# A change to a kernel

A Trainium2 kernel in Tile for eight cores. Each change is traced through the code before it is run; then its result is given, and at the end why.

## The inputs

From the reference program:

~~~python
D_MODEL = 1024
BATCH = 1
SEQ = 512
DEPTH = 1
CHUNK = 64
GMLP_GROUPS = 8
GMLP_GROUP_DIM = 64
GMLP_WIDTH = GMLP_GROUPS * GMLP_GROUP_DIM
GMLP_BLOCK = 128
DIFF_HEADS = 8
DIFF_QK_DIM = 64
DIFF_V_DIM = 2 * DIFF_QK_DIM
DIFF_QK_WIDTH = DIFF_HEADS * 2 * DIFF_QK_DIM
DIFF_WIDTH = DIFF_HEADS * DIFF_V_DIM
Q_BLOCK = 128
N_GROUPS = 4
EXPERTS_PER_GROUP = 8
N_EXPERTS = N_GROUPS * EXPERTS_PER_GROUP
EXPERT_TOPK = 2
EXPERT_HIDDEN = 512
DISPATCH_BLOCK = 256
ALPHA = (2.0 * DEPTH) ** 0.25
BETA = (8.0 * DEPTH) ** -0.25
LN_EPS = 1e-5
RMS_EPS = 1e-5
OFF_U = 0
OFF_V = OFF_U + GMLP_WIDTH
OFF_Q = OFF_V + GMLP_WIDTH
OFF_K = OFF_Q + DIFF_QK_WIDTH
OFF_VAL = OFF_K + DIFF_QK_WIDTH
OFF_GA = OFF_VAL + DIFF_WIDTH
OFF_GB = OFF_GA + D_MODEL
IN_WIDTH = OFF_GB + D_MODEL
kernel_name = 'hybrid_gmlp_diffattn_hmoe_deepnorm'
~~~

The reference program's inputs, by name, type and shape, before any split over the cores:

~~~text
x: bfloat16 [1, 512, 1024]
w_in: bfloat16 [1, 1024, 6144]
b_in: bfloat16 [1, 6144]
sg_ln_g: bfloat16 [1, 512]
sg_ln_b: bfloat16 [1, 512]
sg_w: bfloat16 [1, 8, 128, 128]
sg_b: bfloat16 [1, 8, 128]
w_branch_a: bfloat16 [1, 512, 1024]
lam_q1: bfloat16 [1, 64]
lam_k1: bfloat16 [1, 64]
lam_q2: bfloat16 [1, 64]
lam_k2: bfloat16 [1, 64]
subln_g: bfloat16 [1, 128]
w_branch_b: bfloat16 [1, 1024, 1024]
w_out: bfloat16 [1, 1024, 1024]
ln1_g: bfloat16 [1, 1024]
ln1_b: bfloat16 [1, 1024]
w_group: bfloat16 [1, 1024, 4]
b_group: bfloat16 [1, 4]
w_expert: bfloat16 [1, 1024, 32]
b_expert: bfloat16 [1, 32]
w_gate: bfloat16 [1, 32, 1024, 512]
w_up: bfloat16 [1, 32, 1024, 512]
w_down: bfloat16 [1, 32, 512, 1024]
ln2_g: bfloat16 [1, 1024]
ln2_b: bfloat16 [1, 1024]
~~~

## The kernel

This version passes the check below.

~~~python
import math
from contextlib import ExitStack
import numpy as np
import concourse.bass as bass
import concourse.tile as tile
from concourse import mybir
BF = mybir.dt.bfloat16
F32 = mybir.dt.float32
AF = mybir.ActivationFunctionType
OP = mybir.AluOpType
AX = mybir.AxisListType
GROUPS = [list(range(8))]
ALPHA = 2.0 ** 0.25
ALL8 = ("core_a", "core_b", "hbm")
CAP = 64
def input_shard_spec():
    return {
        "sg_ln_g": (None, ALL8),
        "sg_ln_b": (None, ALL8),
        "sg_w": (None, ALL8, None, None),
        "sg_b": (None, ALL8, None),
        "w_gate": (None, ALL8, None, None),
        "w_up": (None, ALL8, None, None),
        "w_down": (None, ALL8, None, None),
    }
def _split(v):
    import ml_dtypes
    hi = float(np.float32(v).astype(ml_dtypes.bfloat16))
    return hi, float(np.float32(v - hi).astype(ml_dtypes.bfloat16))
def _consts():
    p = np.arange(128)
    ident = np.eye(128, dtype=np.float32)
    upper = (p[:, None] < p[None, :]).astype(np.float32)
    sel = np.zeros((128, 4, 64), np.float32)
    for q in range(4):
        sel[p, q, q * 16 + p % 16] = 1.0
    iota = np.tile(np.arange(1, 65, dtype=np.float32), (128, 1))
    sel2 = np.zeros((128, 128), np.float32)
    sel2[0, 0:64] = 1.0
    sel2[1, 64:128] = 1.0
    cb = np.concatenate([upper, sel.reshape(128, 256), iota, sel2], axis=1)
    half = (p[:, None] % 64 == p[None, :] % 64).astype(np.float32) * 0.5
    diag = np.zeros((8, 128, 128), np.float32)
    alibi = np.zeros((8, 2, 512), np.float32)
    kk = np.arange(512)
    for h in range(8):
        slope = 2.0 ** -(h + 1)
        d = np.where(p[None, :] > p[:, None], -2.0 * slope * (p[None, :] - p[:, None]), 0.0)
        diag[h] = np.where(p[None, :] // 64 > p[:, None] // 64, -1e30, d)
        alibi[h, 0] = slope * 64 * (kk // 64)
        alibi[h, 1] = slope * (kk % 64)
    return ident, cb, half, diag, alibi
def kernel(tc, ins, outs):
    nc = tc.nc
    import ml_dtypes
    id_np, cb_np, half_np, diag_np, alibi_np = _consts()
    bf = ml_dtypes.bfloat16
    cb_d = nc.inline_tensor(cb_np.astype(bf), name="cb")
    id_d = nc.inline_tensor(id_np.astype(bf), name="idm")
    half_d = nc.inline_tensor(half_np.astype(np.float32), name="halfm")
    diag_d = nc.inline_tensor(diag_np.astype(bf), name="diagm")
    alibi_d = nc.inline_tensor(alibi_np.astype(bf), name="alibim")
    x, w_in, b_in = ins["x"], ins["w_in"], ins["b_in"]
    dep = mybir.DependencyInfo(mybir.DependencyClass.Sync, mybir.DependencyReason.DATA)
    with tc.sbuf_pool(name="sb", bufs=1) as sb, tc.sbuf_pool(name="wk", bufs=2) as wk, tc.psum_pool(
        name="ps", bufs=1
    ) as ps:
        def gbank(name):
            return ps.tile([128, 512], F32, name=name, tag="g", bufs=6)
        def tbank(name):
            return ps.tile([128, 1024], BF, name=name, tag="tp", bufs=2)
        ident = sb.tile([128, 128], BF, name="ident")
        xt = sb.tile([128, 4, 1024], BF, name="xt", tag="sA")
        x2 = x[0].rearrange("(i p) d -> p i d", p=128)
        for i in range(4):
            nc.sync.dma_start(out=xt[:, i, :], in_=x2[:, i, :])
        nc.scalar.dma_start(out=ident[:], in_=id_d[:, :])
        ident = ident[:]
        ones = sb.tile([128, 128], BF, name="ones")
        nc.vector.memset(ones[:], 1.0)
        ones = ones[:]
        actw = sb.tile([128, 2], F32, name="actw")
        nc.scalar.activation(actw[:, 0:1], ones[:, 0:1], AF.Gelu)
        pid = nc.sync.partition_id()
        apid = nc.scalar.partition_id()
        gpid = nc.gpsimd.partition_id()
        wgt = sb.tile([128, 8, 256], BF, name="wgt", tag="sD")
        wqk = sb.tile([128, 8, 2, 128], BF, name="wqk", tag="sE")
        wvv = sb.tile([128, 8, 192], BF, name="wvv", tag="sF")
        wu = sb.tile([128, 8, 128], BF, name="wu", tag="sG")
        win = w_in[0].rearrange("(k p) c -> p k c", p=128)
        win_qk = w_in[0][:, 1024:3072].rearrange("(k p) (j c) -> p k j c", p=128, j=2)
        nc.sync.dma_start(out=wvv[:, :, 128:192], in_=win[:, :, bass.ds(512 + pid * 64, 64)])
        nc.sync.dma_start(out=wvv[:, :, 0:128], in_=win[:, :, bass.ds(3072 + pid * 128, 128)])
        nc.sync.dma_start(out=wu[:, :, 0:64], in_=win[:, :, bass.ds(pid * 64, 64)])
        for j in range(2):
            nc.sync.dma_start(out=wqk[:, :, j, :], in_=win_qk[:, :, j, bass.ds(pid * 128, 128)])
        nc.sync.dma_start(out=wgt[:], in_=win[:, :, bass.ds(4096 + pid * 256, 256)])
        brow = sb.tile([1, 832], BF, name="brow")
        b2 = b_in[:, :]
        nc.scalar.dma_start(out=brow[:, 0:256], in_=b2[:, bass.ds(4096 + apid * 256, 256)])
        b3 = b2[:, 1024:4096].rearrange("a (j c) -> a j c", j=3)
        nc.scalar.dma_start(
            out=brow[:, 256:640].rearrange("a (j c) -> a j c", j=3), in_=b3[:, :, bass.ds(apid * 128, 128)]
        )
        nc.scalar.dma_start(out=brow[:, 640:704], in_=b2[:, bass.ds(512 + apid * 64, 64)])
        nc.scalar.dma_start(out=brow[:, 704:768], in_=b2[:, bass.ds(apid * 64, 64)])
        qT = [sb.tile([66, 512], BF, name=f"qT{c}") for c in range(2)]
        kT = [sb.tile([66, 512], BF, name=f"kT{c}") for c in range(2)]
        for c in range(2):
            nc.gpsimd.memset(qT[c][64:66, :], 1.0)
            nc.gpsimd.dma_start(out=kT[c][64:66, :], in_=alibi_d[bass.ds(gpid, 1), :, :].rearrange("a p c -> (a p) c"))
        rows = sb.tile([1, 704], BF, name="rows")
        roff = {}
        off = 0
        for n, ap in (
            ("lam_q1", ins["lam_q1"][:, :]), ("lam_k1", ins["lam_k1"][:, :]),
            ("lam_q2", ins["lam_q2"][:, :]), ("lam_k2", ins["lam_k2"][:, :]),
            ("sg_ln_g", ins["sg_ln_g"][:, :]), ("sg_ln_b", ins["sg_ln_b"][:, :]),
            ("sg_b", ins["sg_b"][0]), ("subln_g", ins["subln_g"][:, :]),
            ("b_group", ins["b_group"][:, :]), ("b_expert", ins["b_expert"][:, :]),
        ):
            w = ap.shape[1]
            eng = nc.sync if n in ("sg_b", "b_group", "b_expert") else nc.gpsimd
            eng.dma_start(out=rows[:, off : off + w], in_=ap)
            roff[n] = (off, off + w)
            off += w
        def row(a, b=None):
            return rows[:, roff[a][0] : roff[b or a][1]]
        sgw = sb.tile([128, 128], BF, name="sgw")
        nc.sync.dma_start(out=sgw[:], in_=ins["sg_w"][0, 0])
        diag = sb.tile([128, 128], BF, name="diag")
        nc.sync.dma_start(out=diag[:], in_=diag_d[bass.ds(pid, 1), :, :].rearrange("a p c -> (a p) c"))
        wa = sb.tile([128, 4, 1024], BF, name="wa", tag="sC")
        wb = sb.tile([128, 8, 1024], BF, name="wb", tag="sH")
        wo = sb.tile([128, 8, 1024], BF, name="wo", tag="sI")
        cb = sb.tile([128, 576], BF, name="cbt")
        upper, iota1, sel2 = cb[:, 0:128], cb[:, 384:448], cb[0:2, 448:576]
        lnr = sb.tile([2, 4, 512], BF, name="lnr", tag="sL")
        xs = sb.tile([128, 512], BF, name="xs")
        wr = sb.tile([128, 8, 36], BF, name="wr")
        halfm = sb.tile([128, 128], F32, name="halfmt")
        DEPTH = 6
        queue = []
        def load(out, in_):
            d = nc.sync.dma_start(out=out, in_=in_)
            if len(queue) >= DEPTH:
                tc.add_manual_dep(d.ins, queue[-DEPTH].ins.name, dep, reason="order")
            queue.append(d)
        LN = ("ln1_g", "ln1_b", "ln2_g", "ln2_b")
        for j in range(4):
            load(out=wa[:, j, :], in_=ins["w_branch_a"][0][j * 128 : j * 128 + 128, :])
        nc.sync.dma_start(out=cb[:], in_=cb_d[:, :])
        for j, n in enumerate(LN):
            nc.sync.dma_start(out=lnr[:, j, :], in_=ins[n][0].rearrange("(h c) -> h c", h=2))
        for hf in range(2):
            nc.sync.dma_start(
                out=xs[hf * 64 : hf * 64 + 64, :], in_=x[0][bass.ds(pid * 64, 64), hf * 512 : hf * 512 + 512]
            )
        for t, n in ((wb, "w_branch_b"), (wo, "w_out")):
            for j in range(16):
                k, c = j // 2, slice(j % 2 * 512, j % 2 * 512 + 512)
                load(out=t[:, k, c], in_=ins[n][0][k * 128 : k * 128 + 128, c])
        nc.sync.dma_start(out=wr[:, :, 0:4], in_=ins["w_group"][0].rearrange("(k p) c -> p k c", p=128))
        nc.sync.dma_start(out=wr[:, :, 4:36], in_=ins["w_expert"][0].rearrange("(k p) c -> p k c", p=128))
        nc.sync.dma_start(out=halfm[:], in_=half_d[:, :])
        wg_t = [sb.tile([128, 8, 512], BF, name=f"wg{e}") for e in range(4)]
        wu_t = [sb.tile([128, 8, 512], BF, name=f"wu{e}") for e in range(2)]
        wd_t = [sb.tile([128, 4, 1024], BF, name=f"wd{e}") for e in range(2)]
        def load_k(t, n, e):
            for k in range(8):
                load(out=t[:, k, :], in_=ins[n][0, e, k * 128 : k * 128 + 128, :])
        def load_n(t, e, n):
            c = slice(n * 512, n * 512 + 512)
            for k in range(4):
                load(out=t[:, k, c], in_=ins["w_down"][0, e, k * 128 : k * 128 + 128, c])
        for e in range(2):
            load_k(wg_t[e], "w_gate", e)
            load_k(wu_t[e], "w_up", e)
        for e in range(2, 4):
            load_k(wg_t[e], "w_gate", e)
        sta = sb.tile([128, 8, 8], F32, name="sta")
        tgr = sb.tile([128, 8, 2, 64], BF, name="tgr")
        sgr = sb.tile([128, 8, 64], BF, name="sgr")
        otr = sb.tile([128, 8, 64], BF, name="otr")
        stack = ExitStack()
        cc = stack.enter_context(
            tc.collective(replica_groups=GROUPS, shared_outs=[sta[:], tgr[:], sgr[:], otr[:]], sems=4)
        )
        mhalf = sb.tile([128, 4], F32, name="mhalf")
        nc.vector.memset(mhalf[:], -0.5)
        epsr = sb.tile([128, 2], F32, name="epsr")
        nc.vector.memset(epsr[:, 0:1], 0.0)
        nc.vector.memset(epsr[:, 1:2], 1e-5)
        lam_init = 0.8 - 0.6 * math.exp(0.0)
        def warm(n, data, gate=None):
            bank = gbank("warm")
            for j in range(n):
                mm = nc.tensor.matmul(bank[:, 0 : data.shape[1]], ones, data, start=True, stop=True)
                if j == 0 and gate is not None:
                    tc.add_manual_dep(mm.ins, gate.ins.name, dep, reason="order")
        warm(22, ones)
        xT = sb.tile([128, 8, 512], BF, name="xT", tag="sB")
        for i in range(4):
            tp = tbank(f"xtp{i}")
            for k in range(8):
                nc.tensor.transpose(tp[:, k * 128 : k * 128 + 128], xt[:, i, k * 128 : k * 128 + 128], ident)
            tpv = tp[:].rearrange("p (k t) -> p k t", k=8)
            x_ins = nc.vector.tensor_copy(out=xT[:, 0:4, i * 128 : i * 128 + 128], in_=tpv[:, 0:4, :])
            nc.scalar.copy(out=xT[:, 4:8, i * 128 : i * 128 + 128], in_=tpv[:, 4:8, :])
        val = sb.tile([128, 4, 128], BF, name="val")
        vg = sb.tile([128, 4, 64], F32, name="vg")
        def vals(i2):
            g = gbank(f"vv{i2}")
            for i in (2 * i2, 2 * i2 + 1):
                dst = g[:, (i % 2) * 192 : (i % 2) * 192 + 192]
                for k in range(8):
                    nc.tensor.matmul(
                        dst, xT[:, k, i * 128 : i * 128 + 128], wvv[:, k, :], start=k == 0, stop=False
                    )
                nc.tensor.matmul(dst, ones[0:1, :], brow[:, 512:704], start=False, stop=True)
            gv = g[:, 0:384].rearrange("p (i c) -> p i c", i=2)
            nc.scalar.activation(vg[:, 2 * i2 : 2 * i2 + 2, :], gv[:, :, 128:192], AF.Gelu)
            nc.vector.tensor_copy(out=val[:, 2 * i2 : 2 * i2 + 2, :], in_=gv[:, :, 0:128])
        vals(0)
        vals(1)
        with tc.issue_after(x_ins.ins):
            nc.vector.tensor_copy(out=brow[:, 768:832], in_=brow[:, 704:768])
            nc.vector.tensor_copy(out=wu[:, :, 64:128], in_=wu[:, :, 0:64])
        bcp = gbank("bcp")
        for j, off in enumerate((0, 128, 256, 384, 704)):
            nc.tensor.matmul(bcp[:, j : j + 1], brow[:, off : off + 128], ones[0:1, 0:1], start=True, stop=True)
        bcol = sb.tile([128, 5], F32, name="bcol")
        nc.vector.tensor_copy(out=bcol[:], in_=bcp[:, 0:5])
        bsc = sb.tile([128, 4], F32, name="bsc")
        nc.vector.tensor_scalar(out=bsc[:, 0:2], in0=bcol[:, 0:2], scalar1=0.5, scalar2=None, op0=OP.mult)
        nc.vector.tensor_scalar(out=bsc[:, 2:3], in0=bcol[:, 2:3], scalar1=0.125, scalar2=None, op0=OP.mult)
        gu = gbank("gu")
        for k in range(8):
            nc.tensor.matmul(gu[:], wu[:, k, :], xT[:, k, :], start=k == 0, stop=k == 7)
        uT = sb.tile([128, 512], BF, name="uT")
        u_ins = nc.scalar.activation(uT[:], gu[:], AF.Gelu, bias=bcol[:, 4:5])
        mis = gbank("mis")
        nc.tensor.matmul(mis[:, 0:1], row("subln_g"), ones[0:1, 0:1], start=True, stop=True)
        nc.tensor.matmul(mis[:, 128:256], ones[0:1, :], row("sg_ln_g", "sg_ln_b"), start=True, stop=True)
        lng = sb.tile([128, 2, 64], F32, name="lng")
        nc.scalar.copy(out=lng[:].rearrange("p a c -> p (a c)"), in_=mis[:, 128:256])
        st = sb.tile([128, 2, 4], F32, name="st")
        vsq = sb.tile([128, 4, 64], F32, name="vsq")
        nc.vector.tensor_reduce(out=st[:, 0, :], in_=vg[:], axis=AX.X, op=OP.add)
        nc.gpsimd.tensor_tensor(out=vsq[:], in0=vg[:], in1=vg[:], op=OP.mult)
        nc.vector.tensor_reduce(out=st[:, 1, :], in_=vsq[:], axis=AX.X, op=OP.add)
        inc = cc.remote_dma_broadcast_einops(
            sta[:], st[:].rearrange("p a b -> p (a b)"), remote_sem=cc.sems[0], repeat="R p f -> S p R f"
        )
        cc.wait_inc(cc.sems[0], inc, acquire=[sta[:]])
        lp = sb.tile([1, 2, 64], F32, name="lp")
        lv = row("lam_q1", "lam_k2").rearrange("a (x y c) -> a x y c", x=2, y=2)
        with tc.issue_after(x_ins.ins):
            nc.vector.tensor_tensor(out=lp[:], in0=lv[:, :, 0, :], in1=lv[:, :, 1, :], op=OP.mult)
        le = sb.tile([1, 4], F32, name="le")
        nc.vector.tensor_reduce(out=le[:, 0:2], in_=lp[:], axis=AX.X, op=OP.add)
        with tc.issue_after(u_ins.ins):
            nc.scalar.activation(le[:, 2:4], le[:, 0:2], AF.Exp)
        lr = sb.tile([1, 1], F32, name="lr")
        onef = sb.tile([1, 128], F32, name="onef")
        nc.vector.memset(onef[:], 1.0)
        sm = sb.tile([128, 8], F32, name="sm")
        nc.vector.tensor_reduce(out=sm[:], in_=sta[:].rearrange("p r f -> p f r"), axis=AX.X, op=OP.add)
        mu = sb.tile([128, 4], F32, name="mu")
        nc.vector.tensor_scalar(out=mu[:], in0=sm[:, 0:4], scalar1=1.0 / 512, scalar2=None, op0=OP.mult)
        mu2 = sb.tile([128, 4], F32, name="mu2")
        nc.vector.tensor_tensor(out=mu2[:], in0=mu[:], in1=mu[:], op=OP.mult)
        vr = sb.tile([128, 4], F32, name="vr")
        nc.vector.scalar_tensor_tensor(
            out=vr[:], in0=sm[:, 4:8], scalar=1.0 / 512, in1=mu2[:], op0=OP.mult, op1=OP.subtract
        )
        rs = sb.tile([128, 4], F32, name="rs")
        nc.vector.tensor_scalar(out=vr[:], in0=vr[:], scalar1=1e-5, scalar2=None, op0=OP.add)
        nc.gpsimd.tensor_tensor(out=rs[:], in0=vr[:], in1=mhalf[:, 0:4], op=OP.pow)
        vn = sb.tile([128, 4, 64], F32, name="vn")
        for i in range(4):
            vn_ins = nc.vector.tensor_scalar(
                out=vn[:, i, :], in0=vg[:, i, :], scalar1=mu[:, i : i + 1], scalar2=rs[:, i : i + 1],
                op0=OP.subtract, op1=OP.mult,
            )
        for j in range(2):
            g = gbank(f"qk{j}")
            for k in range(8):
                qk_ins = nc.tensor.matmul(g[:], wqk[:, k, j, :], xT[:, k, :], start=k == 0, stop=k == 7)
            for c in range(2):
                pc = slice(c * 64, c * 64 + 64)
                if j == 0:
                    nc.scalar.activation(qT[c][0:64, :], g[pc, :], AF.Identity, bias=bsc[pc, 2:3], scale=0.125)
                elif c == 1:
                    nc.scalar.activation(kT[c][0:64, :], g[pc, :], AF.Identity, bias=bcol[pc, 3:4])
                else:
                    with tc.issue_after(vn_ins.ins):
                        k_ins = nc.vector.tensor_scalar(
                            out=kT[c][0:64, :], in0=g[pc, :], scalar1=bcol[pc, 3:4], scalar2=None, op0=OP.add
                        )
        with tc.issue_after(k_ins.ins):
            nc.vector.scalar_tensor_tensor(
                out=lr[:], in0=le[:, 3:4], scalar=-lam_init, in1=le[:, 2:3], op0=OP.add, op1=OP.subtract
            )
        swp = tbank("swp")
        swT = sb.tile([128, 128], BF, name="swT")
        with tc.issue_after(qk_ins.ins):
            nc.tensor.transpose(swp[:, 0:128], sgw[:], ident)
        with tc.issue_after(k_ins.ins):
            nc.vector.tensor_copy(out=swT[:], in_=swp[:, 0:128])
            nc.vector.memset(swT[64:128, 0:64], 0.0)
        mis2 = gbank("mis2")
        nc.tensor.matmul(mis2[:, 0:1], onef[:], lr[:], start=True, stop=True)
        nlam = sb.tile([128, 1], F32, name="nlam")
        with tc.issue_after(k_ins.ins):
            nc.vector.tensor_copy(out=nlam[:], in_=mis2[:, 0:1])
        subc = sb.tile([128, 1], F32, name="subc")
        nc.vector.tensor_scalar(out=subc[:], in0=mis[:, 0:1], scalar1=1.0 - lam_init, scalar2=None, op0=OP.mult)
        vn1 = sb.tile([128, 4, 64], F32, name="vn1")
        nc.gpsimd.tensor_tensor(
            out=vn1[:], in0=vn[:], in1=lng[:, 0, :].unsqueeze(1).to_broadcast([128, 4, 64]), op=OP.mult
        )
        vn2 = sb.tile([128, 4, 2, 64], BF, name="vn2")
        nc.gpsimd.tensor_tensor(
            out=vn2[:, :, 0, :], in0=vn1[:], in1=lng[:, 1, :].unsqueeze(1).to_broadcast([128, 4, 64]), op=OP.add
        )
        nc.gpsimd.tensor_copy(out=vn2[:, :, 1, :], in_=vn2[:, :, 0, :])
        def scores(i):
            nk = (i + 1) * 128
            nm = sb.tile([128, 2], F32, name=f"nm{i}")
            l = sb.tile([128, 2], F32, name=f"l{i}")
            if i > 1:
                sp = [gbank(f"s{i}{c}")[:, 0:nk] for c in range(2)]
            else:
                s2 = gbank(f"s{i}")[:, 0 : 2 * nk].rearrange("p (c k) -> p c k", c=2)
                sp = [s2[:, c, :] for c in range(2)]
            for c in range(2):
                nc.tensor.matmul(sp[c], qT[c][:, i * 128 : nk], kT[c][:, 0:nk], start=True, stop=False)
                nc.tensor.matmul(sp[c][:, i * 128 : nk], ident, diag[:], start=False, stop=True)
                if i > 1:
                    nc.vector.tensor_reduce(out=nm[:, c : c + 1], in_=sp[c], axis=AX.X, op=OP.max, negate=True)
            if i < 2:
                nc.vector.tensor_reduce(out=nm[:], in_=s2, axis=AX.X, op=OP.max, negate=True)
            es = []
            for c in range(2):
                e = sb.tile([128, nk], BF, name=f"e{i}{c}")
                nc.scalar.activation(e[:], sp[c], AF.Exp, bias=nm[:, c : c + 1], accum_out=l[:, c : c + 1])
                es.append(e)
            return es, l
        def weights(i, es, l):
            nk = (i + 1) * 128
            r = sb.tile([128, 2], F32, name=f"r{i}")
            nc.vector.reciprocal(r[:], l[:])
            dg = wk.tile([128, 2, 128], BF, name="dg")
            nc.vector.tensor_scalar(out=dg[:, 0, :], in0=ident, scalar1=r[:, 0:1], scalar2=None, op0=OP.mult)
            nc.vector.tensor_scalar(
                out=dg[:, 1, :], in0=ident, scalar1=r[:, 1:2], scalar2=nlam[:], op0=OP.mult, op1=OP.mult
            )
            at = gbank(f"at{i}")
            for kb in range(i + 1):
                for c in range(2):
                    nc.tensor.matmul(
                        at[:, kb * 128 : kb * 128 + 128], es[c][:, kb * 128 : kb * 128 + 128], dg[:, c, :],
                        start=c == 0, stop=c == 1,
                    )
            ats = wk.tile([128, 512], BF, name="ats")
            if i % 2:
                nc.vector.tensor_copy(out=ats[:, 0:nk], in_=at[:, 0:nk])
            else:
                nc.scalar.copy(out=ats[:, 0:nk], in_=at[:, 0:nk])
            return ats
        oT = sb.tile([128, 512], BF, name="oT")
        def values(i, ats):
            nk = (i + 1) * 128
            o = gbank(f"o{i}")
            for kb in range(i + 1):
                nc.tensor.matmul(
                    o[:, 0:128], ats[:, kb * 128 : kb * 128 + 128], val[:, kb, :], start=kb == 0, stop=kb == i
                )
            ms = sb.tile([128, 1], F32, name=f"ms{i}")
            osq = wk.tile([128, 128], F32, name="osq")
            nc.scalar.activation(osq[:], o[:, 0:128], AF.Square, scale=128.0 ** -0.5, accum_out=ms[:])
            rr = sb.tile([128, 1], F32, name=f"rr{i}")
            nc.gpsimd.tensor_scalar(out=ms[:], in0=ms[:], scalar1=1e-5, scalar2=None, op0=OP.add)
            nc.gpsimd.tensor_tensor(out=rr[:], in0=ms[:], in1=mhalf[:, 0:1], op=OP.pow)
            return o, rr
        def finish(i, o, rr):
            on = wk.tile([128, 128], BF, name="on")
            nc.vector.tensor_scalar(out=on[:], in0=o[:, 0:128], scalar1=rr[:], scalar2=None, op0=OP.mult)
            otp = tbank(f"otp{i}")
            nc.tensor.transpose(otp[:, 0:128], on[:], ident)
            nc.vector.tensor_scalar(
                out=oT[:, i * 128 : i * 128 + 128], in0=otp[:, 0:128], scalar1=subc[:], scalar2=None, op0=OP.mult
            )
        tg = sb.tile([128, 2, 512], BF, name="tg")
        def gates():
            for j in range(2):
                g = gbank(f"gt{j}")
                for k in range(8):
                    nc.tensor.matmul(
                        g[:], wgt[:, k, j * 128 : j * 128 + 128], xT[:, k, :], start=k == 0, stop=k == 7
                    )
                    if k == 7:
                        nc.scalar.activation(tg[:, j, :], g[:], AF.Tanh, bias=bsc[:, j : j + 1], scale=0.5)
                    yield
        gate_steps = gates()
        def gate(n):
            for _ in range(n):
                next(gate_steps, None)
        sc3 = scores(3)
        sc2 = scores(2)
        gate(3)
        at3 = weights(3, *sc3)
        sc1 = scores(1)
        gate(2)
        at2 = weights(2, *sc2)
        sc0 = scores(0)
        gate(2)
        ov3 = values(3, at3)
        at1 = weights(1, *sc1)
        gate(2)
        ov2 = values(2, at2)
        at0 = weights(0, *sc0)
        gate(2)
        ov1 = values(1, at1)
        gate(2)
        ov0 = values(0, at0)
        gate(3)
        finish(3, *ov3)
        finish(2, *ov2)
        inc = 0
        for j in range(2):
            inc += cc.remote_dma_broadcast_einops(
                tgr[:, :, j, :], tg[:, j, :], remote_sem=cc.sems[1], rearrange="R p (S f) -> S p R f"
            )
        cc.wait_inc(cc.sems[1], inc, acquire=[tgr[:]])
        gm = gbank("gm")
        for i in range(4):
            dst = gm[:, i * 128 : i * 128 + 128]
            nc.tensor.matmul(
                dst, vn2[:, i, :, :].rearrange("p a c -> p (a c)"), swT[:], start=True, stop=False
            )
            nc.tensor.matmul(dst, ones[0:1, :], row("sg_b"), start=False, stop=True)
        sgT = sb.tile([128, 512], BF, name="sgT")
        nc.vector.tensor_tensor(out=sgT[:], in0=uT[:], in1=gm[:], op=OP.mult)
        inc = cc.remote_dma_broadcast_einops(
            sgr[:], sgT[:], remote_sem=cc.sems[2], rearrange="R p (S f) -> S p R f"
        )
        cc.wait_inc(cc.sems[2], inc, acquire=[sgr[:]])
        finish(1, *ov1)
        finish(0, *ov0)
        inc = cc.remote_dma_broadcast_einops(
            otr[:], oT[:], remote_sem=cc.sems[3], rearrange="R p (S f) -> S p R f"
        )
        cc.wait_inc(cc.sems[3], inc, acquire=[otr[:]])
        lnp = {}
        for j, n in enumerate(LN):
            g = gbank("lnb" + n)
            nc.tensor.matmul(g[:], sel2, lnr[:, j, :], start=True, stop=True)
            t = sb.tile([128, 512], BF, name=n + "_t")
            nc.scalar.copy(out=t[:], in_=g[:])
            lnp[n] = t
        hi, lo = _split(ALPHA)
        hi2, lo2 = _split(2.0 * ALPHA)
        idl = sb.tile([128, 4, 128], BF, name="idl")
        for j, v in enumerate((hi, lo, hi2, lo2)):
            nc.gpsimd.tensor_scalar(out=idl[:, j, :], in0=ident, scalar1=v, scalar2=None, op0=OP.mult)
        stack.close()
        warm(4, xT[:, 0, :])
        sgk = sb.tile([128, 4, 64], BF, name="sgk")
        sgv = sgr[:].rearrange("p (a b) t -> p a b t", b=2)
        nc.vector.tensor_copy(out=sgk[0:64], in_=sgv[0:64, :, 0, :])
        nc.vector.tensor_copy(out=sgk[64:128], in_=sgv[64:128, :, 1, :])
        tgv = tgr[:].rearrange("p r j t -> p (r j t)")
        zT = sb.tile([128, 8, 64], BF, name="zT")
        z12 = sb.tile([128, 2, 512], BF, name="z12", tag="sK")
        z1, z2 = z12[:, 0, :], z12[:, 1, :]
        ya = gbank("ya")
        for m in range(8):
            for k in range(4):
                nc.tensor.matmul(
                    ya[:, m * 64 : m * 64 + 64], wa[:, k, m * 128 : m * 128 + 128], sgk[:, k, :],
                    start=k == 0, stop=k == 3,
                )
        nc.vector.scalar_tensor_tensor(out=z1, in0=tgv[:, 0:512], scalar=1.0, in1=ya[:], op0=OP.add, op1=OP.mult)
        zTf = zT[:].rearrange("p m t -> p (m t)")
        for hf in range(2):
            yb = gbank(f"yb{hf}")
            for m in range(4 * hf, 4 * hf + 4):
                for k in range(8):
                    nc.tensor.matmul(
                        yb[:, (m % 4) * 64 : (m % 4) * 64 + 64], wb[:, k, m * 128 : m * 128 + 128], otr[:, k, :],
                        start=k == 0, stop=k == 7,
                    )
            sl = slice(hf * 256, hf * 256 + 256)
            nc.vector.scalar_tensor_tensor(
                out=z2[:, sl], in0=tgv[:, 512 + hf * 256 : 768 + hf * 256], scalar=1.0, in1=yb[:, 0:256],
                op0=OP.add, op1=OP.mult,
            )
            nc.vector.tensor_tensor(out=zTf[:, sl], in0=z1[:, sl], in1=z2[:, sl], op=OP.add)
        mx = gbank("mx")
        for j in (2, 3):
            nc.tensor.matmul(mx[:], idl[:, j, :], xs[:], start=j == 2, stop=False, skip_group_check=True)
        for k in range(8):
            for hf in range(2):
                nc.tensor.matmul(
                    mx[hf * 64 : hf * 64 + 64, :], zT[:, k, :], wo[:, k, hf * 512 : hf * 512 + 512],
                    start=False, stop=k == 7, skip_group_check=True,
                )
        def layer_norm(s, gam, bet, out, nm, scale):
            bs = sb.tile([128, 6], F32, name=nm + "bs")
            nc.vector.bn_stats(out=bs[:], in_=s[:])
            mv = sb.tile([128, 2], F32, name=nm + "mv")
            nc.vector.bn_aggr(out=mv[:], in_=bs[:])
            nc.vector.scalar_tensor_tensor(
                out=mv[:, 1:2], in0=mv[:, 0:1], scalar=mv[:, 0:1], in1=mv[:, 1:2], op0=OP.mult, op1=OP.add
            )
            pm = gbank(nm + "pm")
            nc.tensor.matmul(pm[:, 0:2], halfm[:], mv[:], start=True, stop=True)
            mm = sb.tile([128, 2], F32, name=nm + "mm")
            nc.vector.scalar_tensor_tensor(
                out=mm[:], in0=epsr[:], scalar=scale * scale, in1=pm[:, 0:2], op0=OP.mult, op1=OP.add
            )
            va = sb.tile([128, 1], F32, name=nm + "va")
            nc.vector.scalar_tensor_tensor(
                out=va[:], in0=mm[:, 0:1], scalar=mm[:, 0:1], in1=mm[:, 1:2], op0=OP.mult, op1=OP.subtract,
                reverse1=True,
            )
            rstd = sb.tile([128, 1], F32, name=nm + "rstd")
            nc.gpsimd.tensor_tensor(out=rstd[:], in0=va[:], in1=mhalf[:, 0:1], op=OP.pow)
            t = sb.tile([128, 512], F32, name=nm + "t", tag="lnt")
            nc.vector.scalar_tensor_tensor(
                out=t[:], in0=s[:], scalar=mm[:, 0:1], in1=gam[:], op0=OP.subtract, op1=OP.mult
            )
            return nc.vector.scalar_tensor_tensor(
                out=out[:], in0=t[:], scalar=rstd[:], in1=bet[:], op0=OP.mult, op1=OP.add
            )
        hall = sb.tile([128, 4, 1024], BF, name="hall", tag="sA")
        Wr = sb.tile([128, 4, 4], F32, name="Wr")
        rec = sb.tile([128, 4, 1024], BF, name="rec", tag="sC")
        fin = sb.tile([128, 8, 512], BF, name="fin")
        cc = stack.enter_context(
            tc.collective(replica_groups=GROUPS, shared_outs=[hall[:], Wr[:], rec[:], fin[:]], sems=6)
        )
        hb = sb.tile([128, 512], BF, name="hb")
        layer_norm(mx, lnp["ln1_g"], lnp["ln1_b"], hb, "l1", 2.0)
        inc = 0
        for hf in range(2):
            inc += cc.remote_dma_broadcast_einops(
                hall[:, :, hf * 512 : hf * 512 + 512], hb[hf * 64 : hf * 64 + 64, :], remote_sem=cc.sems[0],
                repeat="R (q t) f -> S (R t) q f", sizes={"q": 4},
            )
        cc.wait_inc(cc.sems[0], inc, acquire=[hall[:]])
        htp = tbank("htp")
        for c in range(4):
            nc.tensor.transpose(htp[:, c * 128 : c * 128 + 128], hb[:, c * 128 : c * 128 + 128], ident)
        hT = sb.tile([128, 4, 128], BF, name="hT")
        nc.vector.tensor_copy(out=hT[:].rearrange("p c t -> p (c t)"), in_=htp[:, 0:512])
        lgp = gbank("lgp")
        for hf in range(2):
            for c in range(4):
                nc.tensor.matmul(
                    lgp[0:64, 0:36], hT[:, c, hf * 64 : hf * 64 + 64], wr[:, hf * 4 + c, :],
                    start=hf == 0 and c == 0, stop=False,
                )
        nc.tensor.matmul(lgp[0:64, 0:36], ones[0:1, 0:64], row("b_group", "b_expert"), start=False, stop=True)
        warm(6, hb[:])
        lg = lgp[0:64, 0:36]
        ngx = sb.tile([64, 1], F32, name="ngx")
        nc.vector.tensor_reduce(out=ngx[:], in_=lg[:, 0:4], axis=AX.X, op=OP.max, negate=True)
        ge = sb.tile([64, 4], F32, name="ge")
        gs = sb.tile([64, 1], F32, name="gs")
        nc.scalar.activation(ge[:], lg[:, 0:4], AF.Exp, bias=ngx[:], accum_out=gs[:])
        pen = sb.tile([64, 4], F32, name="pen")
        nc.vector.tensor_scalar(out=pen[:], in0=lg[:, 0:4], scalar1=ngx[:], scalar2=0.0, op0=OP.add, op1=OP.is_lt)
        em = sb.tile([64, 32], F32, name="em")
        nc.vector.scalar_tensor_tensor(
            out=em[:].rearrange("p (g e) -> p g e", g=4), in0=pen[:].unsqueeze(2).to_broadcast([64, 4, 8]),
            scalar=-1e30, in1=lg[:, 4:36].rearrange("p (g e) -> p g e", g=4), op0=OP.mult, op1=OP.add,
        )
        nt = sb.tile([64, 1], F32, name="nt")
        nc.vector.tensor_reduce(out=nt[:], in_=em[:], axis=AX.X, op=OP.max, negate=True)
        ee = sb.tile([64, 32], F32, name="ee")
        ee_ins = nc.scalar.activation(ee[:], em[:], AF.Exp, bias=nt[:])
        with tc.issue_after(ee_ins.ins):
            nc.scalar.activation(actw[:, 1:2], ones[:, 0:1], AF.Silu)
        t8 = sb.tile([64, 8], F32, name="t8")
        nc.vector.max(out=t8[:], in_=em[:])
        ek = sb.tile([64, 32], F32, name="ek")
        esum = sb.tile([64, 1], F32, name="esum")
        nc.vector.scalar_tensor_tensor(
            out=ek[:], in0=em[:], scalar=t8[:, 1:2], in1=ee[:], op0=OP.is_ge, op1=OP.mult, accum_out=esum[:]
        )
        rinv = sb.tile([64, 2], F32, name="rinv")
        nc.vector.reciprocal(rinv[:, 0:1], gs[:])
        nc.vector.reciprocal(rinv[:, 1:2], esum[:])
        W = sb.tile([64, 32], F32, name="W")
        w_ins = nc.vector.tensor_scalar(
            out=W[:], in0=ek[:], scalar1=rinv[:, 0:1], scalar2=rinv[:, 1:2], op0=OP.mult, op1=OP.mult
        )
        inc = cc.remote_dma_broadcast_einops(
            Wr[:], W[:], remote_sem=cc.sems[1], rearrange="R (q t) (S e) -> S (R t) q e", sizes={"q": 4}
        )
        cc.wait_inc(cc.sems[1], inc, acquire=[Wr[:]])
        warm(4, hb[:], w_ins)
        mk = sb.tile([128, 4, 4], BF, name="mk")
        nc.vector.tensor_scalar(out=mk[:], in0=Wr[:], scalar1=0.0, scalar2=None, op0=OP.is_gt)
        pf = gbank("pf")
        pfv = pf[:, 0:16].rearrange("p (q e) -> p q e", q=4)
        nc.tensor.matmul(pfv, upper, mk[:], start=True, stop=False)
        for q in range(3):
            nc.tensor.matmul(
                pfv[:, q + 1 :, :], ones, mk[:, q, :].unsqueeze(1).to_broadcast([128, 3 - q, 4]),
                start=False, stop=q == 2,
            )
        pos = sb.tile([128, 4, 4], BF, name="pos")
        nc.vector.scalar_tensor_tensor(out=pos[:], in0=pfv, scalar=1.0, in1=mk[:], op0=OP.add, op1=OP.mult)
        warm(2, hb[:])
        tot = gbank("tot")
        for q in range(4):
            nc.tensor.matmul(tot[:, 0:4], ones, mk[:, q, :], start=q == 0, stop=q == 3)
        most = sb.tile([128, 1], F32, name="most")
        nc.vector.tensor_reduce(out=most[:], in_=tot[:, 0:4], axis=AX.X, op=OP.max)
        mosti = sb.tile([128, 1], mybir.dt.int32, name="mosti")
        nc.vector.tensor_copy(out=mosti[:], in_=most[:])
        posx = sb.tile([128, 16], F32, name="posx")
        nc.vector.scalar_tensor_tensor(
            out=posx[:].rearrange("p (q e) -> p q e", q=4), in0=pfv, scalar=1.0, in1=mk[:], op0=OP.add, op1=OP.mult
        )
        P01 = sb.tile([128, 16, CAP], BF, name="P01", tag="sF")
        PW = sb.tile([128, 16, CAP], BF, name="PW", tag="sG")
        posf = pos[:].rearrange("p q e -> p (q e)")
        Wf = Wr[:].rearrange("p q e -> p (q e)")
        P01v = P01[:].rearrange("p (q e) s -> p q (e s)", q=4)
        PWv = PW[:].rearrange("p (q e) s -> p q (e s)", q=4)
        for q in range(4):
            nc.vector.tensor_tensor(
                out=P01[:, 4 * q : 4 * q + 4, :], in0=iota1.unsqueeze(1).to_broadcast([128, 4, CAP]),
                in1=posf[:, 4 * q : 4 * q + 4].unsqueeze(2).to_broadcast([128, 4, CAP]), op=OP.is_equal,
            )
        nc.gpsimd.tensor_tensor(
            out=PW[:], in0=P01[:], in1=Wf.unsqueeze(2).to_broadcast([128, 16, CAP]), op=OP.mult
        )
        xeT = sb.tile([128, 8, 256], BF, name="xeT", tag="sD")
        for h in range(2):
            d = [gbank(f"dp{h}{j}") for j in range(2)]
            for q in range(4):
                for k in range(4 * h, 4 * h + 4):
                    nc.tensor.matmul(
                        d[k // 2 % 2][:, (k % 2) * 256 : (k % 2) * 256 + 256], hall[:, q, k * 128 : k * 128 + 128],
                        P01v[:, q, :], start=q == 0 and k % 2 == 0, stop=q == 3, skip_group_check=True,
                    )
            for j in range(2):
                dst = xeT[:, 4 * h + 2 * j : 4 * h + 2 * j + 2, :].rearrange("p k s -> p (k s)")
                if j == 0:
                    nc.vector.tensor_copy(out=dst, in_=d[j][:])
                else:
                    nc.scalar.copy(out=dst, in_=d[j][:])
        PT = sb.tile([128, 2, 4, 128], BF, name="PT")
        ptp = tbank("ptp")
        for pr in range(2):
            for q in range(4):
                nc.tensor.transpose(
                    ptp[:, (pr * 4 + q) * 128 : (pr * 4 + q) * 128 + 128], PWv[:, q, pr * 128 : pr * 128 + 128], ident
                )
        nc.vector.tensor_copy(out=PT[:].rearrange("p a q t -> p (a q t)"), in_=ptp[:])
        wu23 = sb.tile([128, 2, 8, 512], BF, name="wu23", tag="sI")
        wd23 = sb.tile([128, 2, 4, 1024], BF, name="wd23", tag="sH")
        for e in range(2):
            wu_t.append(wu23[:, e])
            wd_t.append(wd23[:, e])
        for e in range(2, 4):
            load_k(wu_t[e], "w_up", e)
        for n in range(2):
            for e in range(4):
                load_n(wd_t[e], e, n)
        ys = sb.tile([128, 2, 1024], BF, name="ys", tag="sE")
        hhs = []
        for pr in range(2):
            gp = gbank(f"gp{pr}")
            up = gbank(f"up{pr}")
            for a in range(2):
                e = 2 * pr + a
                for dstp, wt in ((gp, wg_t), (up, wu_t)):
                    for m in range(4):
                        off = (a * 4 + m) * 64
                        for k in range(8):
                            nc.tensor.matmul(
                                dstp[:, off : off + 64], wt[e][:, k, m * 128 : m * 128 + 128],
                                xeT[:, k, e * 64 : e * 64 + 64], start=k == 0, stop=k == 7,
                            )
            sl = wk.tile([128, 512], BF, name="sl")
            nc.scalar.activation(sl[:], gp[:], AF.Silu)
            hh = sb.tile([128, 2, 4, 64], BF, name=f"hh{pr}")
            nc.vector.tensor_tensor(out=hh[:].rearrange("p a m s -> p (a m s)"), in0=sl[:], in1=up[:], op=OP.mult)
            hhs.append(hh)
        part = sb.tile([128, 4, 1024], BF, name="part", tag="sB")
        late = sb.tile([128, 4, 512], BF, name="late", tag="sL")
        count = nc.values_load(mosti[0:1, 0:1], min_val=0, max_val=512)
        def overflow():
            with tc.If(count > CAP):
                nc.vector.memset(late[:], 0.0)
                with tc.For_i(0, 512 // CAP - 1, 1):
                    nc.vector.tensor_scalar(out=posx[:], in0=posx[:], scalar1=float(CAP), scalar2=None, op0=OP.subtract)
                    nc.vector.tensor_tensor(
                        out=P01[:], in0=iota1.unsqueeze(1).to_broadcast([128, 16, CAP]),
                        in1=posx[:].unsqueeze(2).to_broadcast([128, 16, CAP]), op=OP.is_equal,
                    )
                    nc.vector.tensor_tensor(
                        out=PW[:], in0=P01[:], in1=Wf.unsqueeze(2).to_broadcast([128, 16, CAP]), op=OP.mult
                    )
                    for k in range(8):
                        d = gbank(f"od{k}")
                        for q in range(4):
                            nc.tensor.matmul(
                                d[:, 0:256], hall[:, q, k * 128 : k * 128 + 128], P01v[:, q, :], start=q == 0, stop=q == 3
                            )
                        nc.vector.tensor_copy(out=xeT[:, k, :], in_=d[:, 0:256])
                    otp = tbank("optp")
                    for pr in range(2):
                        for q in range(4):
                            nc.tensor.transpose(
                                otp[:, (pr * 4 + q) * 128 : (pr * 4 + q) * 128 + 128],
                                PWv[:, q, pr * 128 : pr * 128 + 128], ident,
                            )
                    nc.vector.tensor_copy(out=PT[:].rearrange("p a q t -> p (a q t)"), in_=otp[:])
                    for pr in range(2):
                        gp, up = gbank(f"ogp{pr}"), gbank(f"oup{pr}")
                        for a in range(2):
                            e = 2 * pr + a
                            for dstp, wt in ((gp, wg_t), (up, wu_t)):
                                for m in range(4):
                                    off = (a * 4 + m) * 64
                                    for k in range(8):
                                        nc.tensor.matmul(
                                            dstp[:, off : off + 64], wt[e][:, k, m * 128 : m * 128 + 128],
                                            xeT[:, k, e * 64 : e * 64 + 64], start=k == 0, stop=k == 7,
                                        )
                        sl = wk.tile([128, 512], BF, name="sl")
                        nc.scalar.activation(sl[:], gp[:], AF.Silu)
                        nc.vector.tensor_tensor(
                            out=hhs[pr][:].rearrange("p a m s -> p (a m s)"), in0=sl[:], in1=up[:], op=OP.mult
                        )
                    for n in range(2):
                        cs = slice(n * 512, n * 512 + 512)
                        for pr in range(2):
                            yp = gbank(f"oy{pr}{n}")
                            for k in range(4):
                                for a in range(2):
                                    nc.tensor.matmul(
                                        yp[a * 64 : a * 64 + 64, :], hhs[pr][:, a, k, :], wd_t[2 * pr + a][:, k, cs],
                                        start=k == 0, stop=k == 3,
                                    )
                            nc.vector.tensor_copy(out=ys[:, pr, cs], in_=yp[:])
                        for q in range(4):
                            cp = gbank(f"oc{n}{q}")
                            for pr in range(2):
                                nc.tensor.matmul(cp[:], PT[:, pr, q, :], ys[:, pr, cs], start=pr == 0, stop=pr == 1)
                            dst = part[:, q, cs] if n == 0 else late[:, q, :]
                            nc.vector.tensor_tensor(out=dst, in0=dst, in1=cp[:], op=OP.add)
        for n in range(2):
            for pr in range(2):
                yp = gbank(f"yp{pr}{n}")
                for k in range(4):
                    for a in range(2):
                        nc.tensor.matmul(
                            yp[a * 64 : a * 64 + 64, :], hhs[pr][:, a, k, :],
                            wd_t[2 * pr + a][:, k, n * 512 : n * 512 + 512], start=k == 0, stop=k == 3,
                        )
                if pr == 0:
                    nc.vector.tensor_copy(out=ys[:, pr, n * 512 : n * 512 + 512], in_=yp[:])
                else:
                    nc.scalar.copy(out=ys[:, pr, n * 512 : n * 512 + 512], in_=yp[:])
            for q in range(4):
                cp = gbank(f"cp{n}{q}")
                for pr in range(2):
                    nc.tensor.matmul(
                        cp[:], PT[:, pr, q, :], ys[:, pr, n * 512 : n * 512 + 512], start=pr == 0, stop=pr == 1
                    )
                if q % 2 == 0:
                    nc.vector.tensor_copy(out=part[:, q, n * 512 : n * 512 + 512], in_=cp[:])
                else:
                    nc.scalar.copy(out=part[:, q, n * 512 : n * 512 + 512], in_=cp[:])
            sl_ = slice(n * 512, n * 512 + 512)
            if n == 0:
                overflow()
            else:
                with tc.If(count > CAP):
                    for q in range(4):
                        nc.vector.tensor_tensor(out=part[:, q, sl_], in0=part[:, q, sl_], in1=late[:, q, :], op=OP.add)
            inc = cc.remote_dma_broadcast_einops(
                rec[:, :, sl_], part[:, :, sl_], remote_sem=cc.sems[2 + n], rearrange="R (S t) q f -> S (R t) q f"
            )
            cc.wait_inc(cc.sems[2 + n], inc, acquire=[rec[:, :, sl_]])
        acc = gbank("acc")
        for j in range(2):
            nc.tensor.matmul(acc[:], idl[:, j, :], hb[:], start=j == 0, stop=False, skip_group_check=True)
        for n in range(2):
            for q in range(4):
                nc.tensor.matmul(
                    acc[n * 64 : n * 64 + 64, :], cb[:, 128 + q * 64 : 192 + q * 64], rec[:, q, n * 512 : n * 512 + 512],
                    start=False, stop=q == 3, skip_group_check=True,
                )
        ob = sb.tile([128, 512], BF, name="ob")
        layer_norm(acc, lnp["ln2_g"], lnp["ln2_b"], ob, "l2", 1.0)
        ov = outs[0][0].rearrange("(r t) d -> t r d", t=64)
        for hf in range(2):
            pr = slice(hf * 64, hf * 64 + 64)
            inc = cc.remote_dma_broadcast_einops(
                fin[pr], ob[pr], remote_sem=cc.sems[4 + hf], repeat="R p f -> S p R f"
            )
            cc.wait_inc(cc.sems[4 + hf], inc, acquire=[fin[pr]])
            nc.sync.dma_start(out=ov[:, :, hf * 512 : hf * 512 + 512], in_=fin[pr])
        stack.close()
~~~

## The check

Each version is built for the chip and then run in the instruction-level simulator with its race detector on. The run must end, and the outputs must be finite and agree with the reference within bounds. A version can fail by a data race, a semaphore race, a deadlock, NaN or inf, wrong values, a read of memory that it has not written, or a refusal by the build. The simulator fills memory that was never written with NaN and refuses most reads of bytes that still belong to an earlier tile. Tile gives a tile its slot at its first write; tiles of one tag take their slots in the order in which the code first writes them, while other ready work may be reordered; a deadlock over slots is found when the kernel is built.

## Change 1, to the kernel above

~~~diff
--- before.py
+++ after.py
@@ -170,10 +170,14 @@
         def load_k(t, n, e):
             for k in range(8):
                 load(out=t[:, k, :], in_=ins[n][0, e, k * 128 : k * 128 + 128, :])
+        PIECES = ((0, 512), (512, 256), (768, 256))
         def load_n(t, e, n):
-            c = slice(n * 512, n * 512 + 512)
-            for k in range(4):
-                load(out=t[:, k, c], in_=ins["w_down"][0, e, k * 128 : k * 128 + 128, c])
+            off, width = PIECES[n]
+            c = slice(off, off + width)
+            v = ins["w_down"][0, e].rearrange("(k p) c -> p k c", p=128)
+            step = 512 // width
+            for k in range(0, 4, step):
+                load(out=t[:, k : k + step, c], in_=v[:, k : k + step, c])
         for e in range(2):
             load_k(wg_t[e], "w_gate", e)
             load_k(wu_t[e], "w_up", e)
@@ -541,7 +545,7 @@
         rec = sb.tile([128, 4, 1024], BF, name="rec", tag="sC")
         fin = sb.tile([128, 8, 512], BF, name="fin")
         cc = stack.enter_context(
-            tc.collective(replica_groups=GROUPS, shared_outs=[hall[:], Wr[:], rec[:], fin[:]], sems=6)
+            tc.collective(replica_groups=GROUPS, shared_outs=[hall[:], Wr[:], rec[:], fin[:]], sems=7)
         )
         hb = sb.tile([128, 512], BF, name="hb")
         layer_norm(mx, lnp["ln1_g"], lnp["ln1_b"], hb, "l1", 2.0)
@@ -672,7 +676,7 @@
             wd_t.append(wd23[:, e])
         for e in range(2, 4):
             load_k(wu_t[e], "w_up", e)
-        for n in range(2):
+        for n in range(3):
             for e in range(4):
                 load_n(wd_t[e], e, n)
         ys = sb.tile([128, 2, 1024], BF, name="ys", tag="sE")
@@ -759,47 +763,51 @@
                                 nc.tensor.matmul(cp[:], PT[:, pr, q, :], ys[:, pr, cs], start=pr == 0, stop=pr == 1)
                             dst = part[:, q, cs] if n == 0 else late[:, q, :]
                             nc.vector.tensor_tensor(out=dst, in0=dst, in1=cp[:], op=OP.add)
-        for n in range(2):
+        for n, (off, width) in enumerate(PIECES):
+            cs = slice(off, off + width)
             for pr in range(2):
                 yp = gbank(f"yp{pr}{n}")
                 for k in range(4):
                     for a in range(2):
                         nc.tensor.matmul(
-                            yp[a * 64 : a * 64 + 64, :], hhs[pr][:, a, k, :],
-                            wd_t[2 * pr + a][:, k, n * 512 : n * 512 + 512], start=k == 0, stop=k == 3,
+                            yp[a * 64 : a * 64 + 64, 0:width], hhs[pr][:, a, k, :], wd_t[2 * pr + a][:, k, cs],
+                            start=k == 0, stop=k == 3,
                         )
                 if pr == 0:
-                    nc.vector.tensor_copy(out=ys[:, pr, n * 512 : n * 512 + 512], in_=yp[:])
+                    nc.vector.tensor_copy(out=ys[:, pr, cs], in_=yp[:, 0:width])
                 else:
-                    nc.scalar.copy(out=ys[:, pr, n * 512 : n * 512 + 512], in_=yp[:])
+                    nc.scalar.copy(out=ys[:, pr, cs], in_=yp[:, 0:width])
             for q in range(4):
                 cp = gbank(f"cp{n}{q}")
                 for pr in range(2):
-                    nc.tensor.matmul(
-                        cp[:], PT[:, pr, q, :], ys[:, pr, n * 512 : n * 512 + 512], start=pr == 0, stop=pr == 1
-                    )
+                    nc.tensor.matmul(cp[:, 0:width], PT[:, pr, q, :], ys[:, pr, cs], start=pr == 0, stop=pr == 1)
                 if q % 2 == 0:
-                    nc.vector.tensor_copy(out=part[:, q, n * 512 : n * 512 + 512], in_=cp[:])
+                    nc.vector.tensor_copy(out=part[:, q, cs], in_=cp[:, 0:width])
                 else:
-                    nc.scalar.copy(out=part[:, q, n * 512 : n * 512 + 512], in_=cp[:])
-            sl_ = slice(n * 512, n * 512 + 512)
+                    nc.scalar.copy(out=part[:, q, cs], in_=cp[:, 0:width])
             if n == 0:
                 overflow()
             else:
                 with tc.If(count > CAP):
+                    ls = slice(off - 512, off - 512 + width)
                     for q in range(4):
-                        nc.vector.tensor_tensor(out=part[:, q, sl_], in0=part[:, q, sl_], in1=late[:, q, :], op=OP.add)
+                        nc.vector.tensor_tensor(
+                            out=part[:, q, cs], in0=part[:, q, cs], in1=late[:, q, ls], op=OP.add
+                        )
             inc = cc.remote_dma_broadcast_einops(
-                rec[:, :, sl_], part[:, :, sl_], remote_sem=cc.sems[2 + n], rearrange="R (S t) q f -> S (R t) q f"
-            )
-            cc.wait_inc(cc.sems[2 + n], inc, acquire=[rec[:, :, sl_]])
+                rec[:, :, cs], part[:, :, cs], remote_sem=cc.sems[2 + n], rearrange="R (S t) q f -> S (R t) q f"
+            )
+            if n == 0:
+                tc.add_manual_dep(nc.cur_bb.bb.instructions[-1], queue[-1].ins.name, dep, reason="order")
+            cc.wait_inc(cc.sems[2 + n], inc, acquire=[rec[:, :, cs]])
         acc = gbank("acc")
         for j in range(2):
             nc.tensor.matmul(acc[:], idl[:, j, :], hb[:], start=j == 0, stop=False, skip_group_check=True)
-        for n in range(2):
+        for off, width in PIECES:
+            hs, os_ = slice(off // 512 * 64, off // 512 * 64 + 64), slice(off % 512, off % 512 + width)
             for q in range(4):
                 nc.tensor.matmul(
-                    acc[n * 64 : n * 64 + 64, :], cb[:, 128 + q * 64 : 192 + q * 64], rec[:, q, n * 512 : n * 512 + 512],
+                    acc[hs, os_], cb[:, 128 + q * 64 : 192 + q * 64], rec[:, q, off : off + width],
                     start=False, stop=q == 3, skip_group_check=True,
                 )
         ob = sb.tile([128, 512], BF, name="ob")
@@ -808,8 +816,8 @@
         for hf in range(2):
             pr = slice(hf * 64, hf * 64 + 64)
             inc = cc.remote_dma_broadcast_einops(
-                fin[pr], ob[pr], remote_sem=cc.sems[4 + hf], repeat="R p f -> S p R f"
-            )
-            cc.wait_inc(cc.sems[4 + hf], inc, acquire=[fin[pr]])
+                fin[pr], ob[pr], remote_sem=cc.sems[5 + hf], repeat="R p f -> S p R f"
+            )
+            cc.wait_inc(cc.sems[5 + hf], inc, acquire=[fin[pr]])
             nc.sync.dma_start(out=ov[:, :, hf * 512 : hf * 512 + 512], in_=fin[pr])
         stack.close()
~~~

### Trace

1. Hunks in order.
   - `PIECES` holds (0,512), (512,256), (768,256). `load_n` now loads one or two k-blocks per DMA into `wd_t`.
   - The second collective has `sems=7`.
   - The loader loop runs n = 0..2.
   - The output loop runs over three pieces, with partial-width `yp` and `cp`, slices of `ys`, `part`, `rec` and `late`, and sems 2, 3, 4.
   - At n = 0 a manual dependency ties the last emitted instruction to `queue[-1]`.
   - The `acc` matmuls use `acc[hs, os_]`.
   - The `fin` broadcasts move to sems 5 and 6.

2. Do the loads cover every byte of each `wd_t[e]`?
   - n = 0: `step = 1`, k = 0,1,2,3, columns 0:512, four DMAs.
   - n = 1: `step = 2`, k = 0,2, columns 512:768, two DMAs of [128,2,256].
   - n = 2: the same over 768:1024.
   - The source `v` is [128,4,1024] from `(k p) c -> p k c`, so `v[p,k,c]` is row k*128+p, the same row as the old slice. Destination and source are both [128,2,256], with partitions in dim 0 and 512-byte runs. For e = 2,3, `wd_t[e]`, a slice of `wd23`, is [128,4,1024] and slices alike.
   - Each expert has 4+2+2 = 8 DMAs, so the total is 32, equal to the former 2*4*4. Every column is loaded.

3. Can the `DEPTH` chain or a slot block these loads? Load number j waits for j-6 in the same list, always an earlier one. `wd23` takes tag `sH` from `wb`, whose last readers are the `yb` matmuls, long before. `wu23` takes `sI` from `wo`, read by `mx`. Neither tag order changes, and no load waits on a later output piece.

4. Names and closures. `overflow()` assigns its own `n`, `off`, `cs`, `sl` and `gp`, so the kernel-level `cs` and `off` do not leak into it. `load_n` has its own `off` and `width`. `row` reads only `roff`. `os_`, `hs` and `ls` are each set just before use. `PIECES` is bound before the first call of `load_n`.

5. PSUM in the output loop. Each piece takes two `yp` and four `cp` from tag `g` with six buffers, in code order. Trip n = 0 is full width; trips 1 and 2 write columns 0:256 of a bank. Is any stale column read? The copies read `yp[:, 0:width]` and `cp[:, 0:width]`, exactly what the matmuls wrote. For `yp`, a = 0 and a = 1 write partitions 0:64 and 64:128, different quadrants, so each `start=k == 0` clears only its own quadrants' bits, as the Trainium skill's PSUM page states for the zero region. `cp` is one group per bank. Closed.

6. `ys`, `part` and their readers. At n = 1, `ys[:, pr, 512:768]` is written for pr = 0 and 1 before the `cp` matmuls read it; n = 2 uses 768:1024. `part[:, q, cs]` gets q = 0..3 from vector and scalar copies before the broadcast reads `part[:, :, cs]`. While piece 0 is being sent, piece 1 writes other columns. The copies go PSUM to SBUF, on engines that may read PSUM.

7. Overflow branch. `late` is [128,4,512]; `ls` is 0:256 at n = 1 and 256:512 at n = 2, matching what the n = 1 pass of `overflow` accumulates for columns 512:1024. Shapes agree at 256. `wd_t` is read there over 512:1024, which spans pieces 1 and 2, both emitted before the branch and tracked as writes. One oddity: the loop rewrites `hhs` and `PT`, which later pieces read. The old n = 1 trip sat after `overflow()` with the same exposure, so the change adds no new reader of columns beyond 512. Its effect depends on `count > CAP`: 512 tokens times 2 choices over 32 experts averages 32 against 64, so the branch is probably not taken with ordinary inputs, though the input values are not printed. `late` is written and read only under that condition, so not taking it leaves no unwritten read.

8. Semaphores. Rec pieces use `2 + n` = 2, 3, 4; `fin` uses `5 + hf` = 5, 6; hall and `Wr` use 0 and 1. That is seven distinct indices for `sems=7`. Each has a single wait with its own `inc`, so no wait can be met by another piece's increments. Had `fin` stayed at 4, it would have shared with n = 2; `cc.sems[5 + hf]` removes that.

9. Broadcast shapes. `part[:, :, cs]` is [128,4,width]; `(S t)` gives S = 8, t = 16. Receiver `rec[:, :, cs]` is [128,4,width] as `(R t) q f`. The three column ranges tile 0:1024, and each is acquired before `acc` reads it.

10. The manual dependency. `queue[-1]` is the last `load`, e = 3, n = 2, k = 2. The code after `overflow()` emits the broadcast, then takes `nc.cur_bb.bb.instructions[-1]`, the broadcast's last instruction. Could a cycle form? The load waits only on earlier loads and on `wb` readers, and none of those needs `rec`. The load is also emitted before the conditional block, so no later `wait_inc` stands ahead of it in traced order. Every core's load is local. Whether the builder accepts an instruction taken from the block list is not shown by the printed lines; the call otherwise has the form used in `load`.

11. `acc`. The two `idl` matmuls write all 128 partitions and 512 columns, the first with `start=True`, setting the bits over the whole bank. Pieces follow with `start=False`:
    - (0,512) to `acc[0:64, 0:512]`;
    - (512,256) to `acc[64:128, 0:256]`;
    - (768,256) to `acc[64:128, 256:512]`.

    Each adds onto set bits. `stop=q == 3` has no hardware effect by the same page, and `skip_group_check=True` remains. `rec[:, q, off : off + width]` is width columns, matching `os_`. Column sums equal the old ones.

12. Space. No SBUF tile is added or enlarged. The collective takes one more semaphore.

13. Weighing. Coverage, accumulation, semaphore indices and shapes all close. The riskiest new access is the split `acc` write, closed by the full-width `start=j == 0` matmul. The remaining uncertainty is the manual dependency across the conditional block, where no cycle appears. The forecast is that the version passes.

Verdict before the run: it passes the check (chance of passing: 83 in 100).

### Result

The version passed the check.

## Why change 1 passed

A near version deadlocked:

~~~text
concourse.bass_interp.DeadlockException: Deadlock detected!
Tile od0_1401 (needed by I-1384, BassTileConditionalBlock from kernel.py::706) is waiting for a slot of tag 'g' of pool 'ps' (bufs=6); only 1 of that tag's slots is held (by acc_1345), but this control-flow block can't start until as many are free as its body uses.
If the tiles on a line above must be live at the same time, raise bufs= for their tag or give some of them another tag.
Core 0, ins I-1797, InstRemoteDMABroadcastHostgenTriggerAnt from kernel.py::800 deadlocked waiting for instruction I-1752, InstTensorTensor from kernel.py::765 to complete in instruction I-1797
[cut]
~~~

From that version to this one:

~~~diff
--- before.py
+++ after.py
@@ -764,7 +764,4 @@
                             dst = part[:, q, cs] if n == 0 else late[:, q, :]
                             nc.vector.tensor_tensor(out=dst, in0=dst, in1=cp[:], op=OP.add)
-        acc = gbank("acc")
-        for j in range(2):
-            nc.tensor.matmul(acc[:], idl[:, j, :], hb[:], start=j == 0, stop=False, skip_group_check=True)
         for n, (off, width) in enumerate(PIECES):
             cs = slice(off, off + width)
@@ -804,4 +801,7 @@
                 tc.add_manual_dep(nc.cur_bb.bb.instructions[-1], queue[-1].ins.name, dep, reason="order")
             cc.wait_inc(cc.sems[2 + n], inc, acquire=[rec[:, :, cs]])
+        acc = gbank("acc")
+        for j in range(2):
+            nc.tensor.matmul(acc[:], idl[:, j, :], hb[:], start=j == 0, stop=False, skip_group_check=True)
         for off, width in PIECES:
             hs, os_ = slice(off // 512 * 64, off // 512 * 64 + 64), slice(off % 512, off % 512 + width)
~~~

The place that could most easily have broken is the supply of tag `g` slots (`bufs=6`) around the conditional block opened by `overflow()`. The body uses that tag for `od`, `ogp`, `oup`, `oy` and `oc` tiles, and by the message the block cannot start until as many slots are free as its body uses.

In this version `acc = gbank("acc")` and its two `idl` matmuls stand after the loop over `PIECES`, so `acc` first takes its slot after the block and the `cp` tiles. Every earlier `g` tile is released after its last access, none of which waits on the block, so all six slots can come free.

In the near version those lines stood before the loop. `acc` then held a slot from its first `idl` matmul until `layer_norm(acc, ...)`, which needs `rec`. `rec` needs the piece broadcasts; those need `part`, and `part` is also written inside the block, by the `tensor_tensor` adds into `dst`. The message shows this ring: `od0_1401` waits for a slot, the only one held is by `acc_1345`, and the broadcast I-1797 waits for I-1752, a `tensor_tensor` at line 765, which by the hunk header is the block's add into `dst`. The rule comes from the message: a block waits for its whole slot demand at its start.

On a chip. No chip run of this version is shown, and a pass in the simulator leaves that open.

The trace in hindsight. The forecast was right, but the trace does not name the line that decides the near version. Step 5 lists the `g` tiles per piece and the six buffers, yet never sets them against the conditional block's demand. Step 11 checks `acc` for its written bits and its columns but not for its slot, and step 13 names the split `acc` write as the riskiest access; the near version broke at where `acc` takes its slot.

Step 4's "`row` reads only `roff`" is inexact, since `row` also slices `rows`; the change rebinds neither name, so nothing rests on it. Recounts agree: 32 loads, seven semaphores.

The result settles step 10's doubt whether the builder takes the manual dependency.

To carry over. When a PSUM tile is first written before a Tile conditional block and last read after it, count whether the slots left in its tag cover the block's whole demand, and whether its release depends on that block.
